# A change to a kernel

A Trainium2 kernel in Tile for eight cores. Each change is traced through the code before it is run; then its result is given, and at the end why.

## The inputs

From the reference program:

~~~python
D_MODEL = 2048
BATCH = 1
SEQ = 256
DEPTH = 1
CHUNK = 64
EPS = 1e-6
M_HEADS = 8
M_HEAD_DIM = D_MODEL // M_HEADS
M_WIDTH = M_HEADS * M_HEAD_DIM
M_CONV = 4
A_HEADS = 8
A_QK_DIM = D_MODEL // (2 * A_HEADS * 2) * 2
A_V_DIM = 2 * A_QK_DIM
A_QK_WIDTH = A_HEADS * 2 * A_QK_DIM
A_WIDTH = A_HEADS * A_V_DIM
Q_BLOCK = 128
ALIBI_SLOPES = 2.0 ** (-8.0 * np.arange(1, A_HEADS + 1) / A_HEADS)
D_FF = 5632
FF_CONV = 3
IN_SIZES = (2 * M_WIDTH,
            M_WIDTH,
            M_WIDTH,
            2 * M_HEADS,
            A_QK_WIDTH,
            A_QK_WIDTH,
            A_WIDTH,
            2 * D_MODEL)
IN_TOTAL = int(sum(IN_SIZES))
IN_SPLITS = [int(s) for s in np.cumsum(IN_SIZES)[:-1]]
kernel_name = 'hybrid_mlstm_diffattn_convffn'
_drawn_inputs = setup_float32
def setup_float32(seed: int = 0) -> dict:
    key = jax.random.key(0)
    ks = jax.random.split(key, 24)
    f32 = jnp.float32
    def nrm(k, shape, scale):
        return jax.random.normal(k, shape, f32) * scale
    def gain(k, n):
        return 1.0 + nrm(k, (DEPTH, n), 0.02)
    b_i = nrm(ks[3], (DEPTH, M_HEADS), 0.1)
    b_f = jnp.linspace(3.0, 6.0, M_HEADS, dtype=f32)[None, :] + nrm(ks[4], (DEPTH, M_HEADS), 0.1)
    return {
        'x': nrm(ks[0], (BATCH, SEQ, D_MODEL), 1.0),
        'g_pre_mix': gain(ks[1], D_MODEL),
        'w_in': nrm(ks[2], (DEPTH, D_MODEL, IN_TOTAL), D_MODEL ** -0.5),
        'b_gates': jnp.concatenate([b_i, b_f], axis=-1),
        'm_conv_w': nrm(ks[5], (DEPTH, M_CONV, 2 * M_WIDTH), M_CONV ** -0.5),
        'm_conv_b': nrm(ks[6], (DEPTH, 2 * M_WIDTH), 0.02),
        'm_head_norm': gain(ks[7], M_WIDTH),
        'lambda_q1': nrm(ks[8], (DEPTH, A_QK_DIM), 0.1),
        'lambda_k1': nrm(ks[9], (DEPTH, A_QK_DIM), 0.1),
        'lambda_q2': nrm(ks[10], (DEPTH, A_QK_DIM), 0.1),
        'lambda_k2': nrm(ks[11], (DEPTH, A_QK_DIM), 0.1),
        'a_head_norm': gain(ks[12], A_WIDTH),
        'w_branch_m': nrm(ks[13], (DEPTH, M_WIDTH, D_MODEL), M_WIDTH ** -0.5),
        'w_branch_a': nrm(ks[14], (DEPTH, A_WIDTH, D_MODEL), A_WIDTH ** -0.5),
        'w_out': nrm(ks[15], (DEPTH, D_MODEL, D_MODEL), D_MODEL ** -0.5),
        'g_post_mix': gain(ks[16], D_MODEL),
        'g_pre_ffn': gain(ks[17], D_MODEL),
        'w_up': nrm(ks[18], (DEPTH, D_MODEL, 2 * D_FF), D_MODEL ** -0.5),
        'ffn_conv_w': nrm(ks[19], (DEPTH, FF_CONV, 2 * D_FF), FF_CONV ** -0.5),
        'ffn_conv_b': nrm(ks[20], (DEPTH, 2 * D_FF), 0.02),
        'w_down': nrm(ks[21], (DEPTH, D_FF, D_MODEL), D_FF ** -0.5),
        'g_post_ffn': gain(ks[22], D_MODEL),
    }
def setup_float32(seed=0):
    import zlib
    import numpy as np
    out = dict(_drawn_inputs(seed))
    spreads = {}
    factors = {'m_conv_b': 8.0,
     'm_head_norm': 6.09,
     'a_head_norm': 4.23,
     'g_post_mix': 3.504,
     'g_pre_ffn': 3.415,
     'ffn_conv_b': 3.428,
     'g_post_ffn': 4.887}
    for name, (base, spread) in spreads.items():
        noise = np.random.default_rng([zlib.crc32(name.encode()), seed]).standard_normal(out[name].shape)
        drawn = base * np.exp(spread * noise) if base else spread * noise
        out[name] = __import__('jax').numpy.asarray(drawn.astype(out[name].dtype))
    for name, factor in factors.items():
        out[name] = (out[name] * factor).astype(out[name].dtype)
    return out
def setup_inputs():
    return {k: jnp.asarray(v).astype(jnp.bfloat16) for k, v in setup_float32(0).items()}
~~~

## The kernel

This version passes the check below.

~~~python
import ml_dtypes
import numpy as np
import concourse.bass as bass
from concourse import mybir
ALL = ("core_a", "core_b", "hbm")
BF = mybir.dt.bfloat16
F32 = mybir.dt.float32
ACT = mybir.ActivationFunctionType
OP = mybir.AluOpType
AX = mybir.AxisListType
D = 2048
S = 256
KT = 16
W = 256
FF = 5632
FFC = 704
EPS = 1e-6
OFF = dict(mq=0, mk=2048, mv=4096, mo=6144, gi=8192, gf=8200, aq=8208, ak=10256, av=12304, gm=14352, ga=16400)
def input_shard_spec():
    return {
        "m_head_norm": (None, ALL),
        "a_head_norm": (None, ALL),
        "g_post_mix": (None, ALL),
        "g_post_ffn": (None, ALL),
        "w_branch_m": (None, None, ALL),
        "w_branch_a": (None, None, ALL),
        "w_out": (None, None, ALL),
        "w_down": (None, None, ALL),
    }
def _tables(nc):
    bf = ml_dtypes.bfloat16
    p = np.arange(128)
    mask = np.where(p[None, :] >= p[:, None], 0.0, -1e30)
    slopes = 2.0 ** (-8.0 * np.arange(1, 9) / 8)
    ali = np.zeros((8, 128, 640), np.float32)
    ali[:, :, 384:512] = mask
    for q0, off, nk in ((0, 0, 128), (128, 128, 256)):
        q = q0 + p[:, None]
        k = np.arange(nk)[None, :]
        d = np.abs(q - k)
        ok = (k // 64) <= (q // 64)
        for h in range(8):
            ali[h, :, off:off + nk] = np.where(ok, -slopes[h] * d, -1e30)
    return nc.inline_tensor(ali.astype(bf), name="alitab")
def kernel(tc, ins, outs):
    nc = tc.nc
    G = [list(range(8))]
    ali_t = _tables(nc)
    with (
        tc.sbuf_pool(name="wt", bufs=1) as wp,
        tc.sbuf_pool(name="pp", bufs=1) as pp,
        tc.sbuf_pool(name="ov", bufs=1) as ov,
        tc.sbuf_pool(name="wk", bufs=2) as wk,
        tc.psum_pool(name="acc", bufs=4) as accp,
        tc.psum_pool(name="pm", bufs=2) as mp,
        tc.psum_pool(name="pa", bufs=2) as ap_,
    ):
        def P(shape, dt, name):
            return pp.tile(shape, dt, name=name)
        def O(shape, dt, name, off):
            return ov.tile(shape, dt, name=name, offset=off)
        hm_all = O([128, 2, 8, 2, 128], BF, "hm_all", 16384)
        ha_all = O([128, 2, 8, 2, 128], BF, "ha_all", 24576)
        z_all = [P([128, 2, 8, 128], BF, f"z_all{j}") for j in range(2)]
        def after(ins_, dep):
            tc.add_manual_dep(ins_.ins, dep.ins.name, mybir.DependencyInfo(mybir.DependencyClass.Sync, mybir.DependencyReason.DATA), reason="load order")
        wq = []
        def wload(out, in_, gate=None, depth=4):
            d = nc.sync.dma_start(out=out, in_=in_)
            if len(wq) >= depth:
                after(d, wq[-depth])
            if gate is not None:
                after(d, gate)
            wq.append(d)
        ET = mybir.EngineType
        PE_, DV, AC, PL = ET.PE, ET.DVE, ET.Activation, ET.Pool
        gp = nc.gpsimd
        xt = O([128, 2, D], BF, "xt", 0)
        xsrc = ins["x"][0].rearrange("(j p) d -> p j d", p=128)
        identb = P([128, 128], BF, "identb")
        ident = identb[:]
        ptile = P([44, 128], BF, "ptile")
        for c in range(2):
            for j in range(2):
                wload(xt[:, j, c * 1024:(c + 1) * 1024], xsrc[:, j, c * 1024:(c + 1) * 1024])
        spid = nc.sync.partition_id()
        wsrc = ins["w_in"][0].rearrange("(k p) c -> p k c", p=128)
        seg = {}
        segoff = {}
        for i, n in enumerate(("mv", "mq", "mk", "mo", "aq", "ak", "av", "gm", "ga")):
            segoff[n] = i * 8192 + (512 if i else 0)
        def load_seg(n, h):
            for q in range(2):
                ks = slice(h * 8 + q * 4, h * 8 + q * 4 + 4)
                wload(seg[n][:, ks, 0:256], wsrc[:, ks, bass.ds(spid * 256 + OFF[n], 256)])
        names = ("mq", "mv", "mk", "mo", "aq", "ak", "av", "gm", "ga")
        for n in names:
            seg[n] = wp.tile([128, KT, 258 if n == "mv" else 256], BF, name=f"w_{n}", offset=segoff[n])
        load_seg("mq", 0)
        load_seg("mq", 1)
        g16 = P([128, KT, 16], BF, "g16")
        wload(g16[:], wsrc[:, :, OFF["gi"]:OFF["gi"] + 16])
        load_seg("mv", 0)
        load_seg("mv", 1)
        for n in names[2:]:
            for h in range(2):
                load_seg(n, h)
        wb = {}
        def load_wb(i):
            n = ("w_branch_m", "w_branch_a", "w_out")[i]
            wb[n] = wp.tile([128, KT, W], BF, name=n, offset=i * 8192 + (512 if i else 0))
            for h in range(4):
                ks = slice(h * 4, (h + 1) * 4)
                wload(wb[n][:, ks, :], ins[n][0].rearrange("(k p) c -> p k c", p=128)[:, ks, :])
        cw = P([5, 512], BF, "cw")
        gb = P([1, 2], BF, "gb")
        ali = P([128, 640], BF, "ali")
        fw = P([4, 2, FFC], BF, "fw")
        xo = P([128, 2, W], BF, "xo")
        gpo = P([128, W], BF, "gpo")
        gfo = P([128, W], BF, "gfo")
        def late_loads():
            gp.dma_start(out=ali[:], in_=ali_t[bass.ds(gpid, 1), :, :].rearrange("a p c -> (a p) c"))
            gp.dma_start(out=ptile[32:34, :], in_=ins["m_head_norm"][0].rearrange("(a b) -> a b", b=128))
            gp.dma_start(out=ptile[34:36, :], in_=ins["a_head_norm"][0].rearrange("(a b) -> a b", b=128))
            gp.dma_start(out=ptile[38:40, :], in_=ins["g_pre_ffn"][0, bass.ds(gpid * 256, 256)].rearrange("(a b) -> a b", b=128))
            gp.dma_start(out=ptile[16:32, :], in_=ins["g_pre_ffn"][0].rearrange("(a b) -> a b", b=128))
            gp.dma_start(out=ptile[36:38, :], in_=ins["g_post_mix"][0].rearrange("(a b) -> a b", b=128))
            for i, n in enumerate(("lambda_q1", "lambda_k1", "lambda_q2", "lambda_k2")):
                gp.dma_start(out=ptile[40 + i:41 + i, :], in_=ins[n][:, :])
        def later_loads():
            gp.dma_start(out=gpo[:], in_=ins["g_post_mix"][0:1, :].to_broadcast([128, W]))
            gp.dma_start(out=gfo[:], in_=ins["g_post_ffn"][0:1, :].to_broadcast([128, W]))
            for i in range(2):
                gp.dma_start(out=fw[0:3, i, :], in_=ins["ffn_conv_w"][0, :, bass.ds(gpid * FFC + i * FF, FFC)])
                gp.dma_start(out=fw[3:4, i, :], in_=ins["ffn_conv_b"][:, bass.ds(gpid * FFC + i * FF, FFC)])
        def acc(shape=(128, W), dt=F32):
            return accp.tile(list(shape), dt, name="acc", tag="acc")
        def pm(shape, dt=F32):
            return mp.tile(list(shape), dt, name="pm", tag="pm")
        def pa(shape, dt=F32):
            return ap_.tile(list(shape), dt, name="pa", tag="pa")
        def mm(out, l, r, a, b):
            nc.tensor.matmul(out, l, r, start=a, stop=b)
        def rsqrt(out, in_, scale):
            nc.vector.tensor_scalar(out, in_, scale, EPS, OP.mult, OP.add)
            nc.gpsimd.tensor_tensor(out, out, nhalf[:, 0:out.shape[-1]], OP.pow)
        def rsqrt_act(out, in_):
            nc.scalar.activation(out, in_, ACT.Sqrt, bias=eps[:], scale=1.0 / D)
            nc.vector.reciprocal(out, out)
        def warm(i, func, src):
            nc.scalar.activation(dmy[:, i:i + 1], src, func, bias=eps[:], scale=0.0)
        def diags(cols):
            dgs = []
            for j in range(2):
                dg = wk.tile([128, 128], F32, name="dg")
                nc.vector.tensor_scalar(dg[:], identf[:], cols[:, j:j + 1], None, OP.mult)
                dgs.append(dg)
            return dgs
        def bcast(dgs, ps):
            for j in range(2):
                mm(ps[:, j * 128:(j + 1) * 128], onesf[:], dgs[j][:], True, True)
        identf = P([128, 128], F32, "identf")
        onesf = P([128, 128], F32, "onesf")
        onesb = P([128, 256], BF, "onesb")
        onerow = P([1, 256], F32, "onerow")
        nhalf = P([128, 2], F32, "nhalf")
        zrow = P([1, 256], F32, "zrow")
        eps = P([128, 1], F32, "eps")
        dmy = P([128, 4], F32, "dmy")
        pT = P([128, 16], F32, "pT")
        hT = O([128, KT, S], BF, "hT", 8192)
        ss = P([128, 2], F32, "ss")
        rstd = P([128, 2], F32, "rstd")
        gbf = P([1, 2], F32, "gbf")
        hrstd = P([128, 2], F32, "hrstd")
        rbc = P([128, S], F32, "rbc")
        cT = P([128, 4, 5], F32, "cT")
        va = P([128, 2, 257], BF, "va")
        gs = P([128, 2, 2], F32, "gs")
        qk = P([128, 4, S], BF, "qk")
        def projT(n, m, mid=None):
            a = acc()
            for k in range(KT):
                mm(a[:], seg[n][:, k, m * 128:(m + 1) * 128], hT[:, k, :], k == 0, k == KT - 1)
                if k == 7 and mid is not None:
                    mid()
            return a
        def projK(n, j, wid, mid=None):
            a = acc([128, wid])
            for k in range(KT):
                mm(a[:], hT[:, k, j * 128:(j + 1) * 128], seg[n][:, k, 0:wid], k == 0, k == KT - 1)
                if k == 7 and mid is not None:
                    mid()
            return a
        cts = {}
        def conv_u(i, a):
            u = wk.tile([128, 3 + S], F32, name="u")
            nc.vector.memset(u[:, 0:3], 0.0)
            nc.vector.tensor_tensor(u[:, 3:], a[:], rbc[:], OP.mult)
            c = wk.tile([128, S], F32, name="c", tag="s1", bufs=3)
            nc.scalar.activation(c[:], u[:, 3:], ACT.Identity, bias=cT[:, i, 4:5], scale=cT[:, i, 3:4])
            cts[i] = (u, c)
        def conv_t(*js):
            for t in (2, 1, 0):
                for i in js:
                    u, c = cts[i]
                    nc.vector.scalar_tensor_tensor(c[:], u[:, t:t + S], cT[:, i, t:t + 1], c[:], OP.mult, OP.add)
        def conv_s(i):
            th = wk.tile([128, S], F32, name="th", tag="s2", bufs=3)
            nc.scalar.activation(th[:], cts[i][1][:], ACT.Tanh, scale=0.5)
            cts[i] += (th,)
        def conv_f(i):
            u, c, th = cts[i]
            nc.vector.scalar_tensor_tensor(qk[:, i, :], th[:], 1.0, c[:], OP.add, OP.mult)
        def xpose(j, k0, n, t_):
            for k in range(n):
                nc.tensor.transpose(t_[:, k, :], xt[:, j, (k0 + k) * 128:(k0 + k + 1) * 128], ident)
            return t_
        def xev_dve(t_, j, k0, n):
            js = slice(j * 128, (j + 1) * 128)
            nc.vector.tensor_tensor(hT[:, k0:k0 + n, js], t_[:, 0:n, :], pT[:, k0:k0 + n].unsqueeze(2).to_broadcast([128, n, 128]), OP.mult)
        def xev_act(t_, j, k0, n):
            for k in range(n):
                nc.scalar.activation(hT[:, k0 + k, j * 128:(j + 1) * 128], t_[:, k, :], ACT.Copy, scale=pT[:, k0 + k:k0 + k + 1])
        ms = tc.manual_schedule(engines={PE_, DV, AC, PL})
        ms.__enter__()
        nc.scalar.dma_start(out=ptile[0:16, :], in_=ins["g_pre_mix"][0].rearrange("(a b) -> a b", b=128))
        gp.memset(ident, 0.0)
        gp.affine_select(out=ident, in_=ident, compare_op=OP.not_equal, fill=1.0, base=0, pattern=[[-1, 128]], channel_multiplier=1)
        nc.vector.memset(onesb[:], 1.0)
        nc.vector.memset(eps[:], EPS)
        apid = nc.scalar.partition_id()
        gpid = nc.gpsimd.partition_id()
        ps = pm([128, 256])
        for i in range(13):
            mm(ps[:], onesb[:, 0:128], onesb[:], i == 0, i == 12)
        for i in range(2):
            nc.scalar.dma_start(out=cw[0:4, i * 256:(i + 1) * 256], in_=ins["m_conv_w"][0, :, bass.ds(apid * 256 + i * 2048, 256)])
            gp.dma_start(out=cw[4:5, i * 256:(i + 1) * 256], in_=ins["m_conv_b"][:, bass.ds(gpid * 256 + i * 2048, 256)])
        gp.dma_start(out=gb[:, 0:1], in_=ins["b_gates"][:, bass.ds(gpid, 1)])
        gp.dma_start(out=gb[:, 1:2], in_=ins["b_gates"][:, bass.ds(gpid + 8, 1)])
        warm(0, ACT.Exp, eps[:])
        nc.vector.memset(onesf[:], 1.0)
        nc.vector.memset(onerow[:], 1.0)
        nc.vector.memset(nhalf[:], -0.5)
        nc.vector.memset(zrow[:], 0.0)
        nc.vector.memset(va[:, :, 256:257], 1.0)
        nc.vector.tensor_copy(identf[:], ident)
        ps = pa([128, 16], BF)
        nc.tensor.transpose(ps[:, 0:16], ptile[0:16, :], ident[0:16, 0:16])
        nc.vector.tensor_copy(pT[:], ps[:, 0:16])
        tx = [[], []]
        for c in range(2):
            for j in range(2):
                tx[j].append(xpose(j, c * 8, 5, acc([128, 8, 128], BF)))
                tx[j].append(xpose(j, c * 8 + 5, 3, (pm, pa)[c]([128, 8, 128], BF)))
        for i in (0, 2):
            for j in range(2):
                xev_dve(tx[j][i], j, (0, 5, 8, 13)[i], 5)
                xev_act(tx[j][i + 1], j, (0, 5, 8, 13)[i + 1], 3)
        junk = [O([128, D], BF, f"junk{j}", 32768 + 4096 * j) for j in range(2)]
        gp.tensor_copy(seg["mv"][:, :, 256:258], g16[:, :, bass.ds(gpid, 2, step=8)])
        gp.tensor_copy(xo[:], xt[:, :, bass.ds(gpid * 256, 256)])
        nc.scalar.activation(junk[0][:], xt[:, 0, :], ACT.Square, accum_out=ss[:, 0:1])
        nc.vector.scalar_tensor_tensor(junk[1][:], xt[:, 1, :], 1.0, xt[:, 1, :], OP.mult, OP.mult, accum_out=ss[:, 1:2])
        rsqrt(rstd[:], ss[:], 1.0 / D)
        h2_all = O([128, 2, 2, 8, 128], BF, "h2_all", 0)
        s2_all = P([128, 8, 2], F32, "s2_all")
        st_all = P([128, 2, 8], F32, "st_all")
        x2_all = P([128, 2, 8, W], BF, "x2_all")
        shared1 = (hm_all, ha_all, *z_all, h2_all, s2_all, st_all)
        cm1 = tc.collective(replica_groups=G, shared_outs=[t[:] for t in shared1], sems=15)
        cc = cm1.__enter__()
        sems = list(cc.sems)
        AG3 = "R p f -> S p R f"
        def gather(dst, src, pat="R p s f -> S p R s f"):
            sem = sems.pop(0)
            inc = cc.remote_dma_broadcast_einops(dst, src, remote_sem=sem, repeat=pat)
            cc.wait_inc(sem, inc, acquire=[dst])
        def mv_evict(j, a):
            nc.vector.tensor_scalar(gs[:, :, j], a[:, 256:258], rstd[:, j:j + 1], None, OP.mult)
            nc.scalar.activation(va[:, j, 0:256], a[:, 0:256], ACT.Copy, scale=rstd[:, j:j + 1])
        grow = O([1, 128, 4], F32, "grow", 32768)
        ab = O([1, 128, 4], F32, "ab", 34816)
        frow = O([1, S], F32, "frow", 36864)
        arow = O([1, S], F32, "arow", 37888)
        fab = O([1, S], F32, "fab", 38912)
        Br = O([1, S], F32, "Br", 39936)
        Mr = P([1, 1, S], F32, "Mr")
        Mbc = P([128, S], F32, "Mbc")
        acol = P([128, 2, 2], F32, "acol")
        dE = P([128, 384], F32, "dE")
        def grow_v(t, g):
            return t[:, :, 2 * g:2 * g + 2].rearrange("o p j -> o j p")
        def jp(t):
            return t.rearrange("o (j p) -> o j p", j=2)
        def gate_rows():
            gp.dma_start(out=grow[:].rearrange("o p q -> o (p q)"), in_=gs[:].rearrange("p g j -> p (g j)"))
        def gate_log():
            nc.vector.tensor_scalar(jp(frow[:]), grow_v(grow, 1), gbf[:, 1:2], None, OP.add)
            nc.vector.scalar_tensor_tensor(fab[:], frow[:], -1.0, frow[:], OP.mult, OP.max)
            nc.scalar.activation(fab[:], fab[:], ACT.Exp, scale=-1.0)
            nc.scalar.activation(fab[:], fab[:], ACT.Ln, bias=1.0)
        def gate_scans():
            nc.vector.scalar_tensor_tensor(fab[:], frow[:], 0.0, fab[:], OP.min, OP.subtract)
            nc.vector.tensor_tensor_scan(Br[:], onerow[:], fab[:], 0.0, OP.mult, OP.add)
            nc.vector.scalar_tensor_tensor(jp(arow[:]), grow_v(grow, 0), gbf[:, 0:1], jp(Br[:]), OP.add, OP.subtract)
            nc.scalar.activation(grow_v(ab, 0), jp(arow[:]), ACT.Copy)
            nc.vector.tensor_tensor_scan(Mr[:, 0, :], zrow[:], arow[:], 0.0, OP.add, OP.max)
            nc.vector.tensor_tensor(Br[:], Br[:], Mr[:, 0, :], OP.add)
            gp.dma_start(out=Mbc[:], in_=Mr[:].to_broadcast([1, 128, S]))
            nc.scalar.activation(grow_v(ab, 1), jp(Br[:]), ACT.Exp, scale=-1.0)
            gp.dma_start(out=acol[:].rearrange("p g j -> p (g j)"), in_=ab[:].rearrange("o p q -> o (p q)"))
        Pm, ew = [], []
        def mlstm_weights():
            nc.vector.scalar_tensor_tensor(dE[:, 0:256], Mbc[:], -1.0, ali[:, 384:640], OP.mult, OP.add)
            nc.vector.scalar_tensor_tensor(dE[:, 256:384], Mbc[:, 128:256], -1.0, ali[:, 384:512], OP.mult, OP.add)
            for s_ in range(2):
                n = 256 - 128 * s_
                d = dE[:, s_ * 256:s_ * 256 + n]
                nc.scalar.activation(d, d, ACT.Exp, bias=acol[:, 0, s_:s_ + 1])
                ew.append(d)
        qa = [acc() for _ in range(2)]
        va_ = [acc([128, 258]) for _ in range(2)]
        def mq_quarter(q):
            for m in range(2):
                for k in range(4 * q, 4 * q + 4):
                    mm(qa[m][:], seg["mq"][:, k, m * 128:(m + 1) * 128], hT[:, k, :], k == 0, k == KT - 1)
        def mv_half(j, h):
            for k in range(8 * h, 8 * h + 8):
                mm(va_[j][:], hT[:, k, j * 128:(j + 1) * 128], seg["mv"][:, k, :], k == 0, k == KT - 1)
        for q in range(4):
            mq_quarter(q)
        mv_half(0, 0)
        mv_half(1, 0)
        dgs = diags(rstd)
        ps = pm([128, S])
        bcast(dgs, ps)
        nc.vector.tensor_copy(rbc[:], ps[:])
        ps = pa([128, 4, 8], BF)
        for i in range(4):
            nc.tensor.transpose(ps[:, i, 0:5], cw[:, i * 128:(i + 1) * 128], ident[0:5, 0:5])
        nc.vector.tensor_copy(cT[:], ps[:, :, 0:5])
        nc.vector.tensor_copy(gbf[:], gb[:])
        nc.vector.tensor_scalar(hrstd[:], rstd[:], 0.5, None, OP.mult)
        conv_u(0, qa[0])
        conv_u(1, qa[1])
        mv_half(0, 1)
        mv_evict(0, va_[0])
        conv_t(0)
        mv_half(1, 1)
        mv_evict(1, va_[1])
        late_loads()
        gate_rows()
        later_loads()
        conv_t(1)
        conv_s(0)
        conv_s(1)
        conv_f(0)
        conv_f(1)
        load_wb(0)
        load_wb(1)
        def mlstm_scores():
            for s_ in range(2):
                n = 256 - 128 * s_
                ps = pa([128, 256])
                for d in range(2):
                    mm(ps[:, 0:n], qk[:, 2 + d, s_ * 128:(s_ + 1) * 128], qk[:, d, s_ * 128:256], d == 0, d == 1)
                p_ = P([128, n], BF, f"Pm{s_}")
                nc.vector.scalar_tensor_tensor(p_[:], ps[:, 0:n], 0.25 / 16.0, ew[s_], OP.mult, OP.mult)
                Pm.append(p_)
        hn = P([128, 2, W], F32, "hn")
        hms = P([128, 2], F32, "hms")
        tos = []
        h1s, h2s = [], []
        hr = P([128, 2], F32, "hr")
        hm_mine = P([128, 2, 2, 128], BF, "hm_mine")
        def mlstm_values():
            for j in range(2):
                ps = pm([128, 257])
                if j == 0:
                    mm(ps[:], Pm[0][:, 0:128], va[:, 0, :], True, True)
                else:
                    mm(ps[:], Pm[0][:, 128:256], va[:, 0, :], True, False)
                    mm(ps[:], Pm[1][:], va[:, 1, :], False, True)
                den = wk.tile([128, 1], F32, name="den")
                nc.vector.scalar_tensor_tensor(den[:], ps[:, 256:257], -1.0, acol[:, 1, j:j + 1], OP.mult, OP.max)
                nc.vector.tensor_tensor(den[:], ps[:, 256:257], den[:], OP.max)
                nc.vector.reciprocal(den[:], den[:])
                nc.vector.tensor_scalar(hn[:, j, :], ps[:, 0:256], den[:], None, OP.mult)
                jk = wk.tile([128, W], BF, name="jk")
                nc.scalar.activation(jk[:], hn[:, j, :], ACT.Square, accum_out=hms[:, j:j + 1])
            for j in range(2):
                h1 = wk.tile([128, W], F32, name="h1")
                nc.vector.scalar_tensor_tensor(h1[:], tos[j][:], 1.0, hn[:, j, :], OP.add, OP.mult)
                h1s.append(h1)
            rsqrt(hr[:], hms[:], 1.0 / W)
        def mlstm_norm():
            for j in range(2):
                h2 = wk.tile([128, W], BF, name="h2")
                nc.vector.tensor_scalar(h2[:], h1s[j][:], hr[:, j:j + 1], 0.5, OP.mult, OP.mult)
                h2s.append(h2)
        def mlstm_out():
            for j in range(2):
                ps = pm([128, 2, 128], BF)
                for s_ in range(2):
                    nc.tensor.transpose(ps[:, s_, :], h2s[j][:, s_ * 128:(s_ + 1) * 128], ident)
                nc.vector.tensor_scalar(hm_mine[:, j, 0, :], ps[:, 0, :], mhn(0), None, OP.mult)
                nc.scalar.activation(hm_mine[:, j, 1, :], ps[:, 1, :], ACT.Copy, scale=mhn(1))
                gather(hm_all[:, j], hm_mine[:, j])
        pT2 = P([128, 44], F32, "pT2")
        ahn_t = P([128, 2], F32, "ahn")
        lp = P([128, 2], F32, "lp")
        le = P([128, 2], F32, "le")
        nlam = P([128, 1], F32, "nlam")
        mhn = lambda s: pT2[:, 32 + s:33 + s]
        g2o = lambda s: pT2[:, 38 + s:39 + s]
        ahn = lambda s: ahn_t[:, s:s + 1]
        def params_a():
            ps = pa([128, 44], BF)
            nc.tensor.transpose(ps[:], ptile[:], ident[0:44, 0:44])
            nc.vector.tensor_copy(pT2[:], ps[:])
            nc.vector.tensor_scalar(ahn_t[:], pT2[:, 34:36], 0.8, None, OP.mult)
            nc.vector.tensor_tensor(lp[:, 0:1], pT2[:, 40:41], pT2[:, 41:42], OP.mult)
            nc.vector.tensor_tensor(lp[:, 1:2], pT2[:, 42:43], pT2[:, 43:44], OP.mult)
        def params_b():
            ps = pa([128, 2])
            mm(ps[:], onesf[:], lp[:], True, True)
            nc.scalar.activation(le[:], ps[:], ACT.Exp)
            nc.vector.scalar_tensor_tensor(nlam[:], le[:, 1:2], -0.2, le[:, 0:1], OP.add, OP.subtract)
        aT = P([128, 4, S], BF, "aT")
        av = P([128, 2, W], BF, "av")
        aoT = P([128, 2, 2, 128], BF, "ha_mine")
        ats, atTs, ons = [], [], []
        def a_evict(i, a):
            nc.vector.scalar_tensor_tensor(aT[:, i, :], a[:], float(128 ** -0.5) if i < 2 else 1.0, rbc[:], OP.mult, OP.mult)
        def attn_scores():
            st_ = []
            for qt in range(2):
                nk = 128 * (qt + 1)
                ps = pa([128, 2, 256])
                for c_ in range(2):
                    mm(ps[:, c_, 0:nk], aT[:, c_, qt * 128:(qt + 1) * 128], aT[:, 2 + c_, 0:nk], True, False)
                    mm(ps[:, c_, 0:nk], ident, ali[:, qt * 128:qt * 128 + nk], False, True)
                st_.append(ps)
            es, ls = [], []
            for qt in range(2):
                nk = 128 * (qt + 1)
                nmx = wk.tile([128, 2], F32, name="nmx")
                nc.vector.tensor_reduce(nmx[:], st_[qt][:, :, 0:nk], AX.X, OP.max, negate=True)
                e = wk.tile([128, 2, 256], F32, name="e")
                l = wk.tile([128, 2], F32, name="l")
                for c_ in range(2):
                    nc.scalar.activation(e[:, c_, 0:nk], st_[qt][:, c_, 0:nk], ACT.Exp, bias=nmx[:, c_:c_ + 1], accum_out=l[:, c_:c_ + 1])
                es.append(e)
                ls.append(l)
            mlstm_norm()
            for qt in range(2):
                nk = 128 * (qt + 1)
                e, l = es[qt], ls[qt]
                nc.vector.reciprocal(l[:], l[:])
                nc.vector.tensor_tensor(l[:, 1:2], l[:, 1:2], nlam[:], OP.mult)
                t0 = wk.tile([128, 256], F32, name="t0")
                nc.vector.tensor_scalar(t0[:, 0:nk], e[:, 0, 0:nk], l[:, 0:1], None, OP.mult)
                at = wk.tile([128, 256], BF, name="at")
                nc.vector.scalar_tensor_tensor(at[:, 0:nk], e[:, 1, 0:nk], l[:, 1:2], t0[:, 0:nk], OP.mult, OP.add)
                ats.append(at)
        def attn_probsT():
            for qt in range(2):
                ps = pa([128, 2, 128], BF)
                for s_ in range(qt + 1):
                    nc.tensor.transpose(ps[:, s_, :], ats[qt][:, s_ * 128:(s_ + 1) * 128], ident)
                atT = wk.tile([128, 2, 128], BF, name="atT")
                nc.vector.tensor_copy(atT[:, 0:qt + 1, :], ps[:, 0:qt + 1, :])
                atTs.append(atT)
        def attn_values():
            ams = wk.tile([128, 2], F32, name="ams")
            pss = []
            for qt in range(2):
                ps = pa([128, 256])
                for s_ in range(qt + 1):
                    mm(ps[:], atTs[qt][:, s_, :], av[:, s_, :], s_ == 0, s_ == qt)
                jk = wk.tile([128, W], BF, name="jk")
                nc.scalar.activation(jk[:], ps[:], ACT.Square, accum_out=ams[:, qt:qt + 1])
                pss.append(ps)
            rsqrt(ams[:], ams[:], 1.0 / W)
            for qt in range(2):
                on = wk.tile([128, W], BF, name="on")
                nc.vector.tensor_scalar(on[:], pss[qt][:], ams[:, qt:qt + 1], None, OP.mult)
                ons.append(on)
        def attn_out():
            for qt in range(2):
                ps = pa([128, 2, 128], BF)
                for s_ in range(2):
                    nc.tensor.transpose(ps[:, s_, :], ons[qt][:, s_ * 128:(s_ + 1) * 128], ident)
                nc.vector.tensor_scalar(aoT[:, qt, 0, :], ps[:, 0, :], ahn(0), None, OP.mult)
                nc.scalar.activation(aoT[:, qt, 1, :], ps[:, 1, :], ACT.Copy, scale=ahn(1))
                gather(ha_all[:, qt], aoT[:, qt])
        ka = [projT("mk", 0)]
        conv_u(2, ka[0])
        gate_log()
        ka.append(projT("mk", 1))
        load_wb(2)
        conv_u(3, ka[1])
        gate_scans()
        moa = [projK("mo", 0, 256)]
        conv_t(2, 3)
        moa.append(projK("mo", 1, 256))
        for j in range(2):
            to = P([128, W], BF, f"to{j}")
            nc.scalar.activation(to[:], moa[j][:], ACT.Tanh, scale=hrstd[:, j:j + 1])
            tos.append(to)
        conv_s(2)
        conv_s(3)
        conv_f(2)
        conv_f(3)
        usrc = ins["w_up"][0].rearrange("(k p) c -> p k c", p=128)
        uA, uB = [], []
        def usl(i, c0, n, ks):
            return usrc[:, ks, bass.ds(spid * FFC + i * FF + c0, n)]
        def load_uA(i, gate=None, h0=0, h1=8):
            if h0 == 0:
                uA.append(wp.tile([128, KT, 384], BF, name=f"uA{i}", offset=25088 + i * 12288))
            for h in range(h0, h1):
                ks = slice(2 * h, 2 * h + 2)
                wload(uA[i][:, ks], usl(i, 0, 384, ks), gate if h == h0 else None)
        def load_uB(c, gate):
            dp = 3
            ks = slice(4 * c, 4 * c + 4)
            t = wp.tile([128, 4, 704], BF, name=f"uB{c}", offset=25088 + 24576 + c * 5632)
            uB.append(t)
            wload(t[:, :, 0:320], usl(0, 384, 320, ks), gate if c == 0 else None, depth=dp)
            wload(t[:, :, 384:704], usl(1, 384, 320, ks), depth=dp)
        def upw(i, k):
            if i < 6:
                return uA[i % 2][:, k, (i // 2) * 128:(i // 2) * 128 + 128]
            t = uB[k // 4][:, k % 4, :]
            c = 256 if i == 10 else (i % 2) * 384 + (i // 2 - 3) * 128
            return t[:, c:c + 128]
        a_evict(0, projT("aq", 0))
        a_evict(1, projT("aq", 1, params_a))
        load_uA(0)
        mlstm_weights()
        a_evict(2, projT("ak", 0))
        mlstm_scores()
        a_evict(3, projT("ak", 1, params_b))
        mlstm_values()
        a0 = projK("av", 0, 256, attn_scores)
        nc.scalar.activation(av[:, 0, :], a0[:], ACT.Copy, scale=rstd[:, 0:1])
        a1 = projK("av", 1, 256)
        nc.scalar.activation(av[:, 1, :], a1[:], ACT.Copy, scale=rstd[:, 1:2])
        mg = P([128, 4, S], BF, "mg")
        def merge_gate(i, mid):
            a = projT("gm" if i < 2 else "ga", i % 2, mid)
            g = wk.tile([128, S], F32, name="g")
            nc.vector.tensor_tensor(g[:], a[:], rbc[:], OP.mult)
            nc.scalar.activation(mg[:, i, :], g[:], ACT.Tanh, scale=0.5)
        fT = P([128, 11, 4], F32, "fT")
        fwm = P([4, 128], BF, "fwm")
        def ffn_taps():
            ps = pm([128, 11, 4], BF)
            for i in range(11):
                src = fwm[:] if i == 10 else fw[:, i % 2, (i // 2) * 128:(i // 2 + 1) * 128]
                nc.tensor.transpose(ps[:, i, :], src, ident[0:4, 0:4])
            nc.vector.tensor_copy(fT[:], ps[:])
        for i in range(2):
            nc.scalar.activation(fwm[:, i * 64:(i + 1) * 64], fw[:, i, 640:704], ACT.Copy)
        merge_gate(0, mlstm_out)
        attn_probsT()
        merge_gate(1, attn_values)
        merge_gate(2, None)
        attn_out()
        merge_gate(3, None)
        warm(0, ACT.Sqrt, mg[:, 3, 0:1])
        z_mine = P([128, 2, 2, 128], BF, "z_mine")
        t1s = [wk.tile([128, S], F32, name="t1") for m in range(2)]
        zl = []
        hl = []
        sq = []
        def branch_m(j):
            js = slice(j * 128, (j + 1) * 128)
            for m in range(2):
                a = acc([128, 128])
                for k in range(KT):
                    mm(a[:], wb["w_branch_m"][:, k, m * 128:(m + 1) * 128], hm_all[:, j, k // 2, k % 2, :], k == 0, k == KT - 1)
                nc.vector.scalar_tensor_tensor(t1s[m][:, js], mg[:, m, js], 1.0, a[:], OP.add, OP.mult)
        def branch_a(j, mid=None):
            js = slice(j * 128, (j + 1) * 128)
            for m in range(2):
                a = acc([128, 128])
                for k in range(KT):
                    mm(a[:], wb["w_branch_a"][:, k, m * 128:(m + 1) * 128], ha_all[:, j, k // 2, k % 2, :], k == 0, k == KT - 1)
                t2 = wk.tile([128, 128], F32, name="t2")
                nc.vector.scalar_tensor_tensor(t2[:], mg[:, 2 + m, js], 1.0, a[:], OP.add, OP.mult)
                zl.append(nc.vector.tensor_tensor(z_mine[:, j, m, :], t1s[m][:, js], t2[:], OP.add))
                gather(z_all[j][:, m], z_mine[:, j, m], AG3)
                if m == 0 and mid is not None:
                    mid()
        st = P([128, 2], F32, "st")
        gmx = P([128, 2, W], F32, "gmx")
        x2 = P([128, 2, W], BF, "x2")
        h2m = P([128, 2, 2, 128], BF, "h2m")
        r1 = P([128, 2], F32, "r1")
        s2 = P([128, 2], F32, "s2")
        tot2 = P([128, 2], F32, "tot2")
        rbc2 = P([128, S], F32, "rbc2")
        dsrc = ins["w_down"][0].rearrange("(r f) c -> f r c", f=FFC)
        wdn = []
        def load_wdn(j):
            t = wp.tile([128, 8, W], BF, name=f"wdn{j}", offset=j * 4096)
            wdn.append(t)
            for h in range(2):
                if j < 5:
                    rs = slice(4 * h, 4 * h + 4)
                    wload(t[:, rs], dsrc[j * 128:j * 128 + 128, rs, :])
                else:
                    wload(t[0:64, 4 * h:4 * h + 4], dsrc[640:704, h::2, :])
            if j == 5:
                wload(t[64:128, 0:4], dsrc[640:704, 1::2, :])
        def mix_mm(j):
            a = acc()
            for s_ in range(2):
                for r in range(8):
                    mm(a[:], z_all[j][:, s_, r, :], wb["w_out"][:, 2 * r + s_, :], s_ == 0 and r == 0, s_ == 1 and r == 7)
            return a
        def mix_stat(j, a):
            jk = wk.tile([128, W], BF, name="jk")
            sq.append(nc.scalar.activation(jk[:], a[:], ACT.Square, scale=0.5, accum_out=st[:, j:j + 1]))
            gather(st_all[:, j].unsqueeze(2), st[:, j:j + 1], AG3)
        def mix_g(j, a):
            nc.vector.scalar_tensor_tensor(gmx[:, j, :], a[:], 0.5, gpo[:], OP.mult, OP.mult)
        def resid(j):
            tot = wk.tile([128, 1], F32, name="tot")
            tj = wk.tile([128, 8], F32, name="tj")
            nc.scalar.activation(tj[:], st_all[:, j], ACT.Copy, accum_out=tot[:])
            rsqrt_act(r1[:, j:j + 1], tot[:])
            nc.vector.scalar_tensor_tensor(x2[:, j, :], gmx[:, j, :], r1[:, j:j + 1], xo[:, j, :], OP.mult, OP.add)
        def h2_out(j):
            ps = pm([128, 2, 128], BF)
            for s_ in range(2):
                nc.tensor.transpose(ps[:, s_, :], x2[:, j, s_ * 128:(s_ + 1) * 128], ident)
            for s_ in range(2):
                hl.append(nc.vector.tensor_scalar(h2m[:, j, s_, :], ps[:, s_, :], g2o(s_), None, OP.mult))
                gather(h2_all[:, j, s_], h2m[:, j, s_], AG3)
        branch_m(0)
        branch_a(0)
        load_uA(1, zl[1], 0, 5)
        branch_m(1)
        y_all = O([128, 2, 8, W], BF, "y_all", 8192)
        y1_all = y_all[:, 1].rearrange("p r f -> p (r f)").rearrange("p (h r f) -> p h r f", h=2, f=128)
        ac_all = [O([128, 8, W], BF, f"ac_all{j}", 16384 + 4096 * j) for j in range(5)]
        ac_all.append(O([128, 8, W], BF, "ac_all5", 16384 + 4096 * 5))
        s5_all = P([128, 2, 8, 2], F32, "s5_all")
        shared3 = (x2_all, y_all, *ac_all, s5_all)
        KO = [2 * r + s_ for s_ in range(2) for r in range(8)]
        def up(i, a, j, mid=None):
            js = slice(0, 256) if j is None else slice(j * 128, (j + 1) * 128)
            jj = slice(0, 2) if j is None else j
            for k in KO:
                if k == 1 and mid is not None:
                    mid()
                mm(a[:, js], upw(i, k), h2_all[:, jj, k % 2, k // 2, :], k == 0, k == KT - 1)
            return a
        early = []
        a0 = mix_mm(0)
        mix_stat(0, a0)
        mix_g(0, a0)
        branch_a(1)
        resid(0)
        ffn_taps()
        h2_out(0)
        load_uA(1, hl[1], 5, 8)
        a1 = mix_mm(1)
        mix_stat(1, a1)
        mix_g(1, a1)
        for c in range(4):
            load_uB(c, sq[1])
        for j in range(6):
            load_wdn(j)
        def second_half():
            resid(1)
            h2_out(1)
            for j in range(2):
                jk = wk.tile([128, W], BF, name="jk")
                nc.scalar.activation(jk[:], x2[:, j, :], ACT.Square, accum_out=s2[:, j:j + 1])
            gather(s2_all[:], s2[:], AG3)
        early = [acc() if i < 4 else pa([128, 256]) for i in range(6)]
        for n, i in enumerate((0, 2, 4, 1, 3, 5)):
            up(i, early[i], 0, second_half if n == 3 else None)
        cm1.__exit__(None, None, None)
        with tc.collective(replica_groups=G, shared_outs=[t[:] if t is not ac_all[5] else t[0:64] for t in shared3], sems=13) as cc:
            sems = list(cc.sems)
            def evict_u(a):
                u = wk.tile([128, 3 + S], F32, name="u")[:, 0:S]
                nc.vector.tensor_tensor(u, a[:], rbc2[:], OP.mult)
                return u
            def conv0(i, u):
                c = wk.tile([128, S], F32, name="fc", bufs=4)
                nc.scalar.activation(c[:], u, ACT.Identity, bias=fT[:, i, 3:4], scale=fT[:, i, 2:3])
                return c
            def taps(*ts):
                for d in (1, 2):
                    for i, u, c in ts:
                        nc.vector.scalar_tensor_tensor(c[:, d:], u[:, 0:S - d], fT[:, i, 2 - d:3 - d], c[:, d:], OP.mult, OP.add)
            def glu(j, ag, av_):
                ug, uv = evict_u(ag), evict_u(av_)
                cg, cv = conv0(2 * j, ug), conv0(2 * j + 1, uv)
                taps((2 * j, ug, cg), (2 * j + 1, uv, cv))
                ge = wk.tile([128, S], F32, name="ge", tag="s2", bufs=3)
                nc.scalar.activation(ge[:], cg[:], ACT.Gelu_apprx_tanh)
                am = P([128, S], BF, f"am{j}")
                gp.tensor_tensor(am[:], ge[:], cv[:], OP.mult)
                gather(ac_all[j][:], am[:], AG3)
            nc.vector.tensor_reduce(tot2[:], s2_all[:].rearrange("p r j -> p j r"), AX.X, OP.add)
            rsqrt_act(tot2[:], tot2[:])
            warm(1, ACT.Gelu_apprx_tanh, tot2[:, 0:1])
            dgs = diags(tot2)
            up(0, early[0], 1)
            up(1, early[1], 1)
            ps = pm([128, S])
            bcast(dgs, ps)
            nc.vector.tensor_copy(rbc2[:], ps[:])
            def glu_last():
                u = evict_u(up(10, acc(), None))
                c = wk.tile([128, S], F32, name="fc", bufs=4)
                nc.vector.tensor_scalar(c[:], u, fT[:, 10, 2:3], fT[:, 10, 3:4], OP.mult, OP.add)
                taps((10, u, c))
                ge = wk.tile([128, S], F32, name="ge", tag="s2", bufs=3)[0:64, :]
                nc.scalar.activation(ge, c[0:64, :], ACT.Gelu_apprx_tanh)
                am = P([64, S], BF, "am5")
                nc.vector.tensor_tensor(am[:], ge, c[64:128, :], OP.mult)
                gather(ac_all[5][0:64], am[:], AG3)
                nc.sync.dma_start(out=ac_all[5][64:128, 0::2, :], in_=ac_all[5][0:64, 1::2, :])
            glu(0, early[0], early[1])
            for j in (1, 2):
                glu(j, up(2 * j, early[2 * j], 1), up(2 * j + 1, early[2 * j + 1], 1))
                for t in uB[2 * j - 2:2 * j]:
                    gp.tensor_copy(t[:, :, 320:384], t[:, :, 640:704])
            for j in (3, 4):
                glu(j, up(2 * j, acc(), None), up(2 * j + 1, acc(), None))
            glu_last()
            nc.scalar.activation(dmy[:, 2:3], fT[:, 0, 0:1], ACT.Sqrt, bias=eps[:], scale=0.0)
            gather(x2_all[:, 0], x2[:, 0, :], AG3)
            s5 = P([128, 2, 2], F32, "s5")
            yg = P([128, 2, W], BF, "yg")
            osrc = outs[0][0].rearrange("(j p) c -> j p c", p=128)
            def down(y, j, c0, n):
                for p_ in range(5):
                    for r in range(8):
                        mm(y, ac_all[p_][:, r, j * 128:(j + 1) * 128], wdn[p_][:, r, c0:c0 + n], p_ == 0 and r == 0, False)
                a5, w5 = ac_all[5][:, :, j * 128:(j + 1) * 128], wdn[5][:, :, c0:c0 + n]
                if j == 0:
                    for r in range(8):
                        mm(y, a5[0:64, r, :], w5[0:64, r // 2 + 4 * (r % 2), :], False, r == 7)
                else:
                    for r in range(4):
                        mm(y, a5[:, 2 * r, :], w5[:, r, :], False, r == 3)
            t5 = P([128, 2], F32, "t5")
            os_ = [O([128, 8, W], BF, f"o{j}", j * 4096) for j in range(2)]
            def rms5(j, na):
                nc.vector.tensor_reduce(t5[:, j:j + 1], s5_all[:, j, :, 0:na], AX.XY, OP.add)
                rsqrt_act(t5[:, j:j + 1], t5[:, j:j + 1])
            def final(j):
                o, t = os_[j], t5[:, j:j + 1]
                def sl(q):
                    return slice(2 * q, 2 * q + 2)
                def src(q):
                    return y_all[:, 0, sl(q), :].rearrange("p r (h f) -> p r h f", h=2) if j == 0 else y1_all[:, :, sl(q), :].rearrange("p h r f -> p r h f")
                def dst(q):
                    return o[:, sl(q), :].rearrange("p r (h f) -> p r h f", h=2)
                def fin(q):
                    nc.vector.tensor_tensor(o[:, sl(q), :], o[:, sl(q), :], x2_all[:, j, sl(q), :], OP.add)
                    (nc.scalar if j == 1 and q in (2, 3) else nc.sync).dma_start(out=osrc[j][:, q * 512:(q + 1) * 512], in_=o[:, sl(q), :])
                for q in (1, 3):
                    nc.scalar.activation(dst(q), src(q), ACT.Copy, scale=t)
                for q in (0, 2):
                    nc.vector.tensor_scalar(dst(q), src(q), t, None, OP.mult)
                for q in (0, 2, 1, 3):
                    fin(q)
            def stat5(j, h, y, jk):
                nc.scalar.activation(jk[:], y[:], ACT.Square, accum_out=s5[:, j, h:h + 1])
            y = acc()
            down(y[:], 0, 0, 256)
            stat5(0, 0, y, wk.tile([128, W], BF, name="jk"))
            gather(s5_all[:, 0, :, 0:1], s5[:, 0, 0:1], AG3)
            nc.vector.tensor_tensor(yg[:, 0, :], y[:], gfo[:], OP.mult)
            gather(y_all[:, 0], yg[:, 0, :], AG3)
            gather(x2_all[:, 1], x2[:, 1, :], AG3)
            ys = [acc([128, 128]) for h in range(2)]
            down(ys[0][:], 1, 0, 128)
            rms5(0, 1)
            nc.vector.tensor_tensor(yg[:, 1, 0:128], ys[0][:], gfo[:, 0:128], OP.mult)
            gather(y1_all[:, 0], yg[:, 1, 0:128], AG3)
            stat5(1, 0, ys[0], wk.tile([128, 128], BF, name="jk1"))
            final(0)
            down(ys[1][:], 1, 128, 128)
            stat5(1, 1, ys[1], wk.tile([128, 128], BF, name="jk1"))
            gather(s5_all[:, 1], s5[:, 1, :], AG3)
            nc.vector.tensor_tensor(yg[:, 1, 128:256], ys[1][:], gfo[:, 128:256], OP.mult)
            gather(y1_all[:, 1], yg[:, 1, 128:256], AG3)
            rms5(1, 2)
            final(1)
        ms.__exit__(None, None, None)
~~~

## The check

Each version is built for the chip and then run in the instruction-level simulator with its race detector on. The run must end, and the outputs must be finite and agree with the reference within bounds. A version can fail by a data race, a semaphore race, a deadlock, NaN or inf, wrong values, a read of memory that it has not written, or a refusal by the build. The simulator fills memory that was never written with NaN and refuses most reads of bytes that still belong to an earlier tile. Tile gives a tile its slot at its first write; tiles of one tag take their slots in the order in which the code first writes them, while other ready work may be reordered; a deadlock over slots is found when the kernel is built.

## Change 1, to the kernel above

~~~diff
--- before.py
+++ after.py
@@ -151,15 +151,17 @@
         def warm(i, func, src):
             nc.scalar.activation(dmy[:, i:i + 1], src, func, bias=eps[:], scale=0.0)
         def diags(cols):
-            dgs = []
-            for j in range(2):
-                dg = wk.tile([128, 128], F32, name="dg")
-                nc.vector.tensor_scalar(dg[:], identf[:], cols[:, j:j + 1], None, OP.mult)
-                dgs.append(dg)
-            return dgs
+            hi = wk.tile([128, 256], BF, name="dhi")
+            lo = wk.tile([128, 256], BF, name="dlo")
+            for j in range(2):
+                nc.vector.tensor_scalar(hi[:, j * 128:(j + 1) * 128], identf[:], cols[:, j:j + 1], None, OP.mult)
+            for j in range(2):
+                js = slice(j * 128, (j + 1) * 128)
+                nc.vector.scalar_tensor_tensor(lo[:, js], identf[:], cols[:, j:j + 1], hi[:, js], OP.mult, OP.subtract)
+            return hi, lo
         def bcast(dgs, ps):
-            for j in range(2):
-                mm(ps[:, j * 128:(j + 1) * 128], onesf[:], dgs[j][:], True, True)
+            for i in range(2):
+                mm(ps[:], onesb[:, 0:128], dgs[i][:], i == 0, i == 1)
         identf = P([128, 128], F32, "identf")
         onesf = P([128, 128], F32, "onesf")
         onesb = P([128, 256], BF, "onesb")
@@ -540,7 +542,7 @@
             return t[:, c:c + 128]
         a_evict(0, projT("aq", 0))
         a_evict(1, projT("aq", 1, params_a))
-        load_uA(0)
+        load_uA(0, None, 0, 5)
         mlstm_weights()
         a_evict(2, projT("ak", 0))
         mlstm_scores()
@@ -645,6 +647,7 @@
                 gather(h2_all[:, j, s_], h2m[:, j, s_], AG3)
         branch_m(0)
         branch_a(0)
+        load_uA(0, zl[0], 5, 8)
         load_uA(1, zl[1], 0, 5)
         branch_m(1)
         y_all = O([128, 2, 8, W], BF, "y_all", 8192)
@@ -769,15 +772,16 @@
                     return y_all[:, 0, sl(q), :].rearrange("p r (h f) -> p r h f", h=2) if j == 0 else y1_all[:, :, sl(q), :].rearrange("p h r f -> p r h f")
                 def dst(q):
                     return o[:, sl(q), :].rearrange("p r (h f) -> p r h f", h=2)
-                def fin(q):
-                    nc.vector.tensor_tensor(o[:, sl(q), :], o[:, sl(q), :], x2_all[:, j, sl(q), :], OP.add)
-                    (nc.scalar if j == 1 and q in (2, 3) else nc.sync).dma_start(out=osrc[j][:, q * 512:(q + 1) * 512], in_=o[:, sl(q), :])
+                def xx(q):
+                    return x2_all[:, j, sl(q), :].rearrange("p r (h f) -> p r h f", h=2)
                 for q in (1, 3):
                     nc.scalar.activation(dst(q), src(q), ACT.Copy, scale=t)
-                for q in (0, 2):
-                    nc.vector.tensor_scalar(dst(q), src(q), t, None, OP.mult)
-                for q in (0, 2, 1, 3):
-                    fin(q)
+                for q in range(4):
+                    if q % 2 == 0:
+                        nc.vector.scalar_tensor_tensor(dst(q), src(q), t, xx(q), OP.mult, OP.add)
+                    else:
+                        nc.vector.tensor_tensor(o[:, sl(q), :], o[:, sl(q), :], x2_all[:, j, sl(q), :], OP.add)
+                    (nc.scalar if j == 1 and q == 2 else nc.sync).dma_start(out=osrc[j][:, q * 512:(q + 1) * 512], in_=o[:, sl(q), :])
             def stat5(j, h, y, jk):
                 nc.scalar.activation(jk[:], y[:], ACT.Square, accum_out=s5[:, j, h:h + 1])
             y = acc()
~~~

### Trace

1. The hunks, in order.
- `diags` and `bcast`: two fp32 `dg` tiles become bf16 `dhi` and `dlo`, each [128,256] in `wk` (2 slots). Two fp32 matmuls into half rows become two bf16 matmuls over the whole `ps`, started by the first.
- `load_uA(0)`: now h = 0..4 only.
- `load_uA(0, zl[0], 5, 8)`: the other three, after `branch_a(0)`, ahead of `load_uA(1, zl[1], 0, 5)`.
- `final`: `fin` goes. Quarters 0 and 2 become one `scalar_tensor_tensor`, quarters 1 and 3 keep ACT plus a DVE add, and q = 3 of j = 1 moves its output DMA to `nc.sync`.

2. `diags`, by values. For j = 0, `hi[:, 0:128]` gets bf16(identf * cols[:,0]), and j = 1 fills 128:256. Then `lo[:, js]` gets identf * cols[:, j] - hi. Off the diagonal both are 0. On it, hi + lo reproduces the fp32 scale to about 16 bits of significand, far finer than the bf16 data that it scales. Every column of both tiles is written before `bcast` reads it.

3. Are the operands legal? `identf` is fp32 SBUF, `hi` is bf16 SBUF and `cols[:, j:j+1]` is an fp32 [P,1] scalar. All start at partition 0, so no quadrants differ. An existing call also mixes bf16 with fp32: `scalar_tensor_tensor(t2[:], mg[:, 2 + m, js], 1.0, a[:], ...)`. The hi-to-lo read on DVE is a tile dependency that Tile orders with a semaphore.

4. `bcast`. `mm(ps[:], onesb[:, 0:128], dgs[i][:], i == 0, i == 1)` has K = 128, M = 128, N = 256, which is 1 KiB of one bank. The Trainium skill (PSUM) has the first matmul clear the written bits of its bank and quadrants and a later one without the flag add. Here i = 0 overwrites columns 0:256 and i = 1 adds to the same columns. Both calls pass `pm([128, S])`, so the shape fits. `onesb` is filled by `nc.vector.memset(onesb[:], 1.0)` and never rewritten. Partition p receives the column sum, which is scale[q] for each q. Row order j*128+p is kept, so `rbc` and `rbc2` hold the former meaning.

5. Slots and space. `diags` runs twice, on `rstd` and on `tot2`, so `dhi` and `dlo` are each made twice against two slots; no slot wait arises. Space is near the limit and needs a sum:
- `wp` ends at 66048 + 8192 = 74240 (`ga`); uB ends lower, at 49664 + 22528 = 72192.
- `ov` ends at 40960.
- `pp`: the early tables and gathers through `gfo` about 16.4 KB; through `qk` about 24.6 KB; `x2_all` brings about 32.9 KB; through `mg` about 47.7 KB; the rest, with five full `am` rows, about 59.1 KB.
- `wk`: u 2112, s1 and s2 6144, h1 2048, h2 and jk 2048, e 4096, t0 2048, at/atT/on 3072, g and t1 4096, t2 1024, fc 4096, jk1 512, small ones about 400, and dhi + dlo 2048: about 33.7 KB.

The total is near 208,000 bytes against about 208 KiB. Growth is 2048 - 1024 = 1024 bytes, and it fits.

6. `load_uA(0, None, 0, 5)`. With h0 == 0 the tile is appended, at 25088..37376, over `mo` and part of `aq`. h = 0 writes k 0:2 and h = 4 writes k 8:10. The second call has h0 = 5, so no second tile is appended, and h = 5, 6, 7 write k 10:12, 12:14, 14:16. All 16 rows exist. `uA[0]` stays index 0 and uA1 is appended next, so `upw` with `i % 2` picks correctly.

7. Does the gate exist, and can it close a cycle? `branch_a(0)` appends z adds for m = 0 and m = 1, so `zl[0]` exists. It needs `wb["w_branch_m"]`, `wb["w_branch_a"]` and the two gathered halves. Both weights are loaded by `load_wb(0)` and `load_wb(1)`, long before. No matmul before `zl[0]` reads `uA[0]`; its first reader is `up(0, early[0], 0)` after `h2_out(0)`. The SP queue held at h = 5 therefore withholds nothing that the gate needs. The next load waits on `zl[1]`, a later DVE instruction with the same sources. Depth waits `wq[-4]` point backwards only, so the wait graph stays acyclic.

8. Can a matmul read rows 10..15 too early? `up` reads `uA[0][:, k, ...]`, a tracked read of the tile the DMAs write, in program order after them. Tile waits for the DMA's full count, so late arrival costs time only.

9. `final`, shapes. `dst(q)`, `src(q)` and `xx(q)` are each [128, 2, 2, 128]. For j = 1, `src` steps r by 128 and h by 1024, giving y1[p,h,r,f]; `xx` at (r,h,f) is x2[r, h*128+f], matching `dst`. The result y * t + x2 equals the two former steps without the bf16 rounding between them.

10. Is a three-free-dimension `scalar_tensor_tensor` encodable? For j = 0 the dims collapse to a contiguous run. For j = 1, steps 128, 1024, 1 do not collapse. The former `tensor_scalar` took the same `dst` and `src`. The Trainium skill says that the two-tensor layout has three 3-D patterns with no immediate. It does not give the layout of the form with a scalar, so a two-dimension limit is conceivable but no line shows it. Other calls here use at most two free dims, for example `jp(arow[:])`. This stays open as the main risk.

11. `final`, order. ACT writes quarters 1 and 3, and the DVE adds wait for them by tile tracking. The DVE writes quarters 0 and 2, which are disjoint. Each output DMA follows its quarter's last write. For j = 1 only q = 2 uses the ACT queue, after ACT's own two activations. `x2_all[:, j]` is acquired by its gather, and no semaphore count changes: the gathers are untouched, so `sems=15` and `sems=13` keep their uses.

12. Weighing. No race, count error or wait cycle follows from the changed lines. The riskiest new access is the j = 1 fused read of `y1_all` with its three-dim pattern; its values and ordering close at step 9 and at the gather's acquire, while its encoding is closed only by analogy with the former `tensor_scalar`. The forecast is a pass, with a refusal by the build as the leading alternative.

Verdict before the run: it passes the check (chance of passing: 64 in 100).

### Result

The version was refused by the build.

~~~text
AssertionError: scalar_tensor_tensor: in0 lowers to [[4096, 128], [128, 2], [1024, 2], [1, 128]], which has 3 free dimensions of more than one element; the compiler back end takes at most two besides the partition dimension (contiguous dimensions merge: slice or rearrange the operand so that they do, or issue one scalar_tensor_tensor per outer index) (the compiler back end: "ScalarTensorTensor instruction requires 2D or 3D inputs")
~~~

## Trying a fix

Step 10 named this risk: `in0` is `src(q)` at j = 1, whose [128, 2], [1024, 2], [1, 128] are r, h and f, one free dimension beyond the two allowed. Issuing one `scalar_tensor_tensor` per h keeps the fusion; j = 0 merges and stays whole.

~~~diff
--- before.py
+++ after.py
@@ -779,5 +779,6 @@
                 for q in range(4):
                     if q % 2 == 0:
-                        nc.vector.scalar_tensor_tensor(dst(q), src(q), t, xx(q), OP.mult, OP.add)
+                        for v in ((slice(0, 2),) if j == 0 else (0, 1)):
+                            nc.vector.scalar_tensor_tensor(dst(q)[:, :, v, :], src(q)[:, :, v, :], t, xx(q)[:, :, v, :], OP.mult, OP.add)
                     else:
                         nc.vector.tensor_tensor(o[:, sl(q), :], o[:, sl(q), :], x2_all[:, j, sl(q), :], OP.add)
~~~

With h fixed, the j = 1 source merges to one run of 256 elements, while `dst` and `xx` keep [256, 2], [1, 128]. The two halves are disjoint and cover the quarter before its output DMA. No tile or semaphore is added, and space recounts to about 207,800 of about 212,800 bytes. What remains is a fault hidden by the early refusal, in the gated load or the bf16 broadcast; both recount cleanly. Chance of passing: 88 in 100.

The patched version passed the check.

The run confirms that one `scalar_tensor_tensor` per h is accepted and that the values agree within the bounds; the patched version was not run on a chip. The patch cures the fault and adds no ordering. For j = 1 it costs one more instruction in each of quarters 0 and 2, which now take two each. Splitting by r instead would also leave two free dimensions. No run tested the gated load or the bf16 broadcast alone.

## Why change 1 failed

The printed message states the rule: a `scalar_tensor_tensor` operand may have at most two free dimensions of more than one element after contiguous ones merge. The earlier kernel gave the same `src(q)` to `tensor_scalar` and `activation`, which its passing build accepted, and its add was a separate `tensor_tensor` on contiguous slices. The build refuses the failing version, so no program exists.

The trace in hindsight. Step 10 found rightly that for j = 1 "steps 128, 1024, 1 do not collapse". It then set beside this "The former `tensor_scalar` took the same `dst` and `src`", which says nothing of a different instruction with one more tensor input; the step rightly left the point open as the main risk.

The step's own remark about the other calls was the warning: they use at most two free dimensions. The skill's 3-D patterns belong to another layout and settle neither outcome, so nothing in view supported a pass on this point. The false step is step 12: it counted the encoding as "closed only by analogy with the former `tensor_scalar`" and forecast a pass.

Step 9 checked values, sizes and steps, all correctly, but left the count of dimensions after merging to step 10.

In step 7, "the same sources" holds for the weights and the gathered halves; as an instruction `zl[1]` reads `t1s[1]` and its own `t2`, and the acyclic conclusion stands. Step 5's `pp` and `wk` totals were rounded, although only about 5 KiB remained; the patched version keeps `dhi` and `dlo`, and it passed.

To carry over. When a `tensor_scalar` is fused with an add into `scalar_tensor_tensor`, lower each operand to step and count pairs, merge what is contiguous, and count the free dimensions left against this instruction's limit of two. Acceptance by the previous instruction settles nothing.
